# A change to a kernel

A Trainium2 kernel in raw Bass. Each change is traced through the code before it is run; then its result is given, and at the end why.

## The inputs

From the reference program:

~~~python
D_MODEL = 1024
BATCH = 1
SEQ = 512
DEPTH = 2
GRID_W = 64
CTX_LEN = 256
ROPE_THETA = 10000.0
EPS = 1e-6
NEG_INF = -1e30
Q_BLOCK = 128
D_FF = 4 * D_MODEL
MLA_HEADS = 8
MLA_NOPE = 64
MLA_ROPE = 32
MLA_V = 64
MLA_Q_RANK = 256
MLA_KV_RANK = 128
MLA_SCALE = (MLA_NOPE + MLA_ROPE) ** -0.5
DIFF_HEADS = 4
DIFF_HD = 64
DIFF_SCALE = DIFF_HD ** -0.5
GQA_HEADS = 8
GQA_KV_HEADS = 2
GQA_GROUP = GQA_HEADS // GQA_KV_HEADS
GQA_HD = 64
NA_HEADS = 8
NA_HD = 64
NA_WIN_ROWS = 8
NA_WIN_COLS = 16
NA_COL_CHUNK = 16
NA_COL_BAND = NA_COL_CHUNK + NA_WIN_COLS
HEAD_SCALE = GQA_HD ** -0.5
EVEN_SPLITS = (MLA_Q_RANK, MLA_KV_RANK, MLA_ROPE,
               DIFF_HEADS * 2 * DIFF_HD, DIFF_HEADS * 2 * DIFF_HD, DIFF_HEADS * 2 * DIFF_HD)
EVEN_IN = sum(EVEN_SPLITS)
EVEN_MIX = MLA_HEADS * MLA_V + DIFF_HEADS * 2 * DIFF_HD
ODD_IN = sum(ODD_SPLITS)
ODD_MIX = GQA_HEADS * GQA_HD + NA_HEADS * NA_HD
kernel_name = 'hybrid_flow_backbone'
_drawn_inputs = setup_inputs
def setup_inputs(seed: int = 0) -> dict:
    key = jax.random.key(seed)
    ks = jax.random.split(key, 22)
    n_even, n_odd = (DEPTH + 1) // 2, DEPTH // 2
    f32 = jnp.float32
    nrm = lambda k, shape: jax.random.normal(k, shape, f32)
    lin = lambda k, shape, fan_in: nrm(k, shape) * fan_in ** -0.5
    gain = lambda k, shape: 1.0 + 0.02 * nrm(k, shape)
    return {
        'x': nrm(ks[0], (BATCH, SEQ, D_MODEL)),
        'c': nrm(ks[1], (BATCH, D_MODEL)),
        'ctx': nrm(ks[2], (BATCH, CTX_LEN, D_MODEL)),
        'c_ctx': nrm(ks[3], (D_MODEL,)),
        'w_ada': lin(ks[4], (DEPTH, D_MODEL, 6 * D_MODEL), D_MODEL),
        'b_ada': 0.01 * nrm(ks[5], (DEPTH, 6 * D_MODEL)),
        'norm_g': gain(ks[6], (DEPTH, 4, D_MODEL)),
        'w_ff1': lin(ks[7], (DEPTH, D_MODEL, D_FF), D_MODEL),
        'w_ff2': lin(ks[8], (DEPTH, D_FF, D_MODEL), D_FF),
        'w_in_even': lin(ks[9], (n_even, D_MODEL, EVEN_IN), D_MODEL),
        'w_out_even': lin(ks[10], (n_even, EVEN_MIX, D_MODEL), EVEN_MIX),
        'mla_q_norm': gain(ks[11], (n_even, MLA_Q_RANK)),
        'mla_w_uq': lin(ks[12], (n_even, MLA_Q_RANK, MLA_HEADS * (MLA_NOPE + MLA_ROPE)), MLA_Q_RANK),
        'mla_kv_norm': gain(ks[13], (n_even, MLA_KV_RANK)),
        'mla_w_ukv': lin(ks[14], (n_even, MLA_KV_RANK, MLA_HEADS * (MLA_NOPE + MLA_V)), MLA_KV_RANK),
        'diff_lambda': 0.1 * nrm(ks[15], (n_even, 4, DIFF_HD)),
        'diff_subln': gain(ks[16], (n_even, 2 * DIFF_HD)),
        'w_in_odd': lin(ks[17], (n_odd, D_MODEL, ODD_IN), D_MODEL),
        'w_out_odd': lin(ks[18], (n_odd, ODD_MIX, D_MODEL), ODD_MIX),
        'gqa_qk_norm': gain(ks[19], (n_odd, 2, GQA_HD)),
        'na_rpb': 0.1 * nrm(ks[20], (n_odd, NA_HEADS, 2 * NA_WIN_ROWS - 1, 2 * NA_WIN_COLS - 1)),
    }
def setup_inputs(seed=0):
    import zlib
    import numpy as np
    out = dict(_drawn_inputs(seed))
    spreads = {}
    factors = {'b_ada': 2.724,
     'mla_q_norm': 8.0,
     'mla_kv_norm': 8.0,
     'diff_subln': 18.868,
     'gqa_qk_norm': 8.0,
     'na_rpb': 8.0}
    for name, (base, spread) in spreads.items():
        noise = np.random.default_rng([zlib.crc32(name.encode()), seed]).standard_normal(out[name].shape)
        drawn = base * np.exp(spread * noise) if base else spread * noise
        out[name] = __import__('jax').numpy.asarray(drawn.astype(out[name].dtype))
    for name, factor in factors.items():
        out[name] = (out[name] * factor).astype(out[name].dtype)
    return out
~~~

## The kernel

This version passes the check below. Parts that the changes do not touch are left out, as marked.

~~~python
from contextlib import ExitStack
import numpy as np
import concourse.bass as bass
from concourse import mybir
F32 = mybir.dt.float32
F32R = mybir.dt.float32r
BF16 = mybir.dt.bfloat16
I32 = mybir.dt.int32
ALU = mybir.AluOpType
ACT = mybir.ActivationFunctionType
AX = mybir.AxisListType
P = 128
D = 1024
KT = D // P
SEQ, CTX = 512, 256
TOK = SEQ + CTX
NT, NTL = TOK // P, SEQ // P
# ... lines 18 to 23 left out
UW = 256
# ... lines 25 to 45 left out
def odd_rounds():
    return ([("gqa", p, t, m) for p in range(4) for t in range(NTL) for m in range(2)]
# ... lines 48 to 59 left out
def build(nc, x, ctx, cols, rows, consts, tables, na_bias, w_ada, w_ada_t, w_ff1, w_ff2, w_in_even,
# ... lines 61 to 63 left out
    N_GQA, N_ODD = 32, len(rounds)
    N_GROUPS = N_GQA // 2 + N_ODD - N_GQA
# ... lines 66 to 87 left out
    with ExitStack() as stack:
        sem = lambda name: stack.enter_context(nc.semaphore(name))
        at = [1152]
        def place(name, shape, dt, offset=None):
            size = int(np.prod(shape[1:])) * (2 if dt == BF16 else 4)
            if offset is None:
                offset = at[0]
                at[0] += (size + 31) // 32 * 32
            return nc.alloc_sbuf_tensor_at(name, shape, dt, offset=offset)
        KB = 1024
# ... lines 98 to 100 left out
        H = at[0]
        h = place("h", [P, NT, D], F32)
        dq2 = place("dq2", [P, 8, TOK], F32R, H)
        A = at[0]
        ahi = place("ahi", [P, KT, TOK], F32R)
        alo = place("alo", [P, KT, TOK], F32R)
# ... lines 107 to 109 left out
        uhi = place("uhi", [P, KT, TOK], F32R)
        ulo = place("ulo", [P, KT, TOK], F32R)
        first_raw = [place(f"first_raw{i}", [P, KT, UW], F32, where)
                     for i, where in enumerate([C, C + 8 * KB, C + 16 * KB, C + 32 * KB, B, B + 8 * KB, B + 16 * KB])]
        prob_diff = place("prob_diff", [P, 3, 2, TOK], F32, A)
        prob = place("prob", [P, 4, TOK], F32, A + 12 * KB)
        mla_hi = place("mla_hi", [P, 4, TOK], F32R, A)
        qr_hi = place("qr_hi", [P, 2, TOK], F32R, A + 24 * KB)
        qr_lo = place("qr_lo", [P, 2, TOK], F32R, A + 30 * KB)
        qstage = place("qstage", [P, NT, UW], F32, A + 18 * KB)
        odiff = place("odiff", [P, NT, 512], F32, A + 36 * KB)
        slots = [place("pair_slots0", [P, 2, 4, TOK], F32R, 1152), place("pair_slots1", [P, 2, 4, TOK], F32R, H)]
        dkeys = place("dkeys", [P, 2, 2, 2, TOK], F32R, 1152 + 24 * KB)
        cqT = place("cqT", [P, 2, TOK], F32, B)
        ckvT = place("ckvT", [P, TOK], F32, B + 6 * KB)
# ... lines 125 to 128 left out
        dk_hi = place("dk_hi", [P, 4, TOK], F32R, C + 10 * KB)
        dk_lo = place("dk_lo", [P, 4, TOK], F32R, C + 34 * KB)
        dif_hi = place("dif_hi", [P, 4, TOK], F32R, C + 10 * KB)
        dif_lo = place("dif_lo", [P, 4, TOK], F32R, C + 22 * KB)
        mla_lo = place("mla_lo", [P, 4, TOK], F32R, C + 34 * KB)
        dv = place("dv", [P, NT, 512], F32, C + 22 * KB)
        gkhi = place("gkhi", [P, 2, TOK], F32R, B)
        gklo = place("gklo", [P, 2, TOK], F32R, B + 6 * KB)
        gq2 = place("gq2", [P, 8, SEQ], F32R, C)
        gv = place("gv", [P, NT, P], F32, C + 44 * KB)
        nq = place("nq", [P, 4, SEQ], F32, C + 16 * KB)
        nkT = place("nkT", [P, 4, TOK], F32, C + 32 * KB)
# ... lines 141 to 146 stand in the diff
        na_lo = place("na_lo", [P, 4, SEQ], F32R, B + 16 * KB)
        G = at[0]
        gate = place("gate", [P, 2, D], F32)
        silu_rows = place("silu_rows", [P, 2, D], F32, G)
# ... lines 151 to 153 left out
        relu = place("relu", [P, 2, TOK], F32)
        rsq = place("rsq", [P, 2, TOK], F32)
# ... lines 156 to 160 left out
        nvc = place("nvc", [P, 2, 512], F32, G)
# ... lines 162 to 167 left out
        krs = place("krs", [64, TOK], F32R)
# ... lines 169 to 175 left out
        tabs = place("tabs", [P, NTL, T_END], F32)
# ... lines 177 to 206 left out
        bank = lambda b, n=512, rows=P: ps[0:rows, 512 * b:512 * b + n]
# ... lines 208 to 221 left out
        s_g = sem("product_done")
# ... lines 223 to 228 left out
        s_m1 = sem("odd_max_done")
        s_e1 = sem("odd_exp_done")
# ... lines 231 to 243 left out
        s_gf = sem("product_copied")
# ... lines 245 to 248 left out
        s_xn = sem("normed")
# ... lines 250 to 286 left out
        tg_index = {}
# ... lines 288 to 309 left out
        norm_groups("pre10", NTL)
# ... lines 311 to 339 left out
        def wait_groups_before(eng, n):
            for mine in (True, False):
                last = [i for i in range(n) if copied_by_scalar(i) == mine]
                if last:
                    wait_group_copied(eng, last[-1])
        def span(s):
            return slice(0, SEQ) if s == 0 else slice(SEQ, TOK)
        def tiles(s):
            return range(0, NTL) if s == 0 else range(NTL, NT)
# ... lines 349 to 352 left out
        def norm_rows(tag, t):
            if tag == "pre00":
                return h[:, t, :]
            return xn[:, t - NTL if tag == "pre10" and t >= NTL else t, :]
# ... lines 357 to 360 left out
        W_OUT1 = W_IN1 + 9
        W_FF1 = W_OUT1 + 4
        G_IN0 = 0
        G_QR = G_IN0 + 8 * NT
# ... lines 365 to 368 left out
        turned_spans = {"nq": [slice(0, SEQ)], "nk": [slice(0, TOK // 2), slice(TOK // 2, TOK)]}
        in1_tiles = [NTL if k == "gq" else 2 * len(turned_spans[k]) if k in turned_spans else NT for k in ODD_KINDS]
        G_OUT1 = G_IN1 + sum(in1_tiles)
        G_END = G_OUT1 + 4 * NTL
# ... lines 373 to 394 left out
        for post, nt in (("post00", NT), ("post01", NT), ("post10", NTL), ("post11", NTL)):
# ... lines 396 to 419 left out
        for tag, layer in (("gate00", 0), ("gate01", 0), ("gate10", 1), ("gate11", 1)):
# ... lines 421 to 424 left out
            return [(k, s) for s in range(2) for k in range(KT)]
        def group_bank(name):
            n = tg_index[name]
            if name[0] in PRODUCTS_END:
# ... lines 429 to 435 stand in the diff
            if i < N_DIFF:
                return [prob_diff[:, i % 3, m, :] for m in range(2)]
            return [prob[:, (i + 2) % 4, :]]
        def even_keys(t):
            return [(0, SEQ), (SEQ, TOK)] if t < NTL else [(SEQ, TOK)]
        def even_ktiles(t):
            return list(range(NT)) if t < NTL else list(range(NTL, NT))
# ... lines 443 to 449 left out
                return slice(0, QH) if m == 0 else slice(0, P)
            if kind == "nope":
                return slice(64 * m, 64 * m + 64)
            return slice(NOPE, QH) if m == 0 else slice(0, ROPE)
# ... lines 454 to 460 stand in the diff
                return pT1[:, i % 4, :]
            return pT1_pair[:, (i - N_GQA) % 3, :]
        def odd_value_of(i):
            return i // 2 if i < N_GQA else N_GQA // 2 + i - N_GQA
        def odd_values_before_copy(i):
            if i < N_GQA:
                return odd_value_of(i - 4) + 1 if i >= 4 else 0
            return odd_value_of(max(i - 3, {N_GQA: 29}.get(i, 31))) + 1
        def odd_transposes_before_exp(i):
            return max(0, i - 3) if i < N_GQA else i - 2
        def odd_output(v, part):
            if v < N_GQA // 2:
                _, p, t, _ = rounds[2 * v]
                return (gqa_hi, gqa_lo)[part][:, p, P * t:P * t + P], None
            _, p, j, _ = rounds[v + N_GQA // 2]
# ... lines 476 to 482 left out
        def hidden_spans(layer, m):
            if layer == 1:
                return [slice(0, SEQ)]
            return [slice(0, SEQ), slice(SEQ, TOK)] if m < 2 else [slice(0, TOK // 2), slice(TOK // 2, TOK)]
        block = stack.enter_context(nc.Block())
        @block.sync
        def _(sp):
# ... lines 490 to 493 left out
            def load_h(batches):
                for b in batches:
                    src = x[0, 2 * P * b:2 * P * b + 2 * P] if b < NTL // 2 else ctx[0]
                    sp.dma_start(h[:, 2 * b:2 * b + 2, :], src.rearrange("(t p) d -> p t d", p=P)).then_inc(s_x[b], 16)
            load_h(range(NTL // 2))
# ... lines 499 to 510 left out
            def band_moves():
                sp.wait_ge(s_gf, G_OUT1)
# ... lines 513 to 519 left out
            def diff_keys(hd):
                for s in (0, 1):
                    for f in range(2):
                        wait_group_copied(sp, tg_index["in0", 4 + hd // 2, f, s])
# ... lines 524 to 546 left out
            def attention_moves():
                sp.wait_ge(s_g, G_QR - NT)
                diff_keys(0)
                sp.wait_ge(s_g, G_QR)
                sp.wait_ge(s_lo, W_OUT0)
                sp.wait_ge(s_ada, 4 * ADA_EARLY)
                wait_group_copied(sp, tg_index["in0", 1, 1, 0])
                wait_group_copied(sp, tg_index["in0", 1, 1, 1])
# ... lines 555 to 641 left out
            sp.wait_ge(s_out, 16 * NTL)
# ... lines 643 to 650 left out
        def _(pe):
            def transposes(name, parts):
                wait_group_copied(pe, tg_index[name] - 4)
# ... lines 654 to 657 left out
            def norm_transposes(tag, k, s):
# ... lines 659 to 661 left out
                if tag in PRODUCTS_END and s == 0 and k < 4:
                    pe.wait_ge(s_gf, PRODUCTS_END[tag] - 3 + k)
# ... lines 664 to 694 left out
            def normed(part, k, a):
                return (ahi, alo)[part][:, k, a]
            def first_products(w, g0, act, nt, order=range(KT)):
                def product(k, s):
# ... lines 699 to 701 left out
                    for t in tiles(s):
# ... lines 703 to 705 left out
                        if k == order[0] and g >= 4:
                            pe.wait_ge(s_gf, g - 3)
# ... lines 708 to 710 left out
                        if k == order[-1]:
                            last.then_inc(s_g, 1)
# ... lines 713 to 721 left out
            def three_pass(dst, lhs, rhs, first, last):
                pe.matmul(dst, lhs[0], rhs[0], start=first, stop=False)
                pe.matmul(dst, lhs[0], rhs[1], start=False, stop=False)
                return pe.matmul(dst, lhs[1], rhs[0], start=False, stop=last)
# ... lines 726 to 746 left out
            def even_attention(tail):
# ... lines 748 to 775 left out
                def probs_t(i):
                    pe.wait_ge(s_pn, i + 1)
                    if i >= 1:
                        pe.wait_ge(s_pta, i)
                        pe.wait_ge(s_ptb, i)
                    src = even_probs(i)[0]
                    n, other = even_split(i)
                    for k in range(n + other):
                        dst = bank(4)[:, P * k:P * k + P] if k < n else bank(5)[:, P * (k - n):P * (k - n) + P]
                        last = pe.transpose(dst, src[:, P * k:P * k + P], ident)
                    last.then_inc(s_t, 1)
                def values(i):
# ... lines 788 to 794 left out
                    for j, k in enumerate(ktiles):
                        cols_ = slice(P * j, P * j + P)
                        first, end = j == 0, j == len(ktiles) - 1
                        if kind == "diff":
                            last = pe.matmul(bank(6, P), pT[:, i % 4, cols_], dv[:, k, P * hd:P * hd + P],
                                             start=first, stop=end)
                            continue
# ... lines 802 to 806 left out
                for i in range(N_EVEN + 5):
                    if i < N_EVEN:
                        scores(i, 0)
                    if 3 <= i < N_EVEN + 3:
                        probs_t(i - 3)
# ... lines 812 to 816 left out
                    if i == 4:
                        pe.wait_ge(s_gf, G_OUT0)
# ... lines 819 to 824 left out
            def odd_attention(tail):
                def scores(i):
# ... lines 827 to 831 left out
                    if kind == "gqa":
                        for a, b in ((0, SEQ), (SEQ, TOK)):
# ... lines 834 to 836 left out
                    else:
                        kb = BAND_START[t]
                        for part in range(2):
                            for m_ in range(2):
                                rows_ = slice(64 * m_, 64 * m_ + 64)
                                keys = (nkT[rows_, p, 0:SEQ].rearrange("p (r c) -> p r c", c=GRID_W)[:, :, kb:kb + BAND]
                                        if part == 0 else nkT[rows_, p, SEQ:TOK])
# ... lines 844 to 846 left out
                def probs_t(i):
                    pe.wait_ge(s_n1, i + 1)
                    if i >= 1:
                        pe.wait_ge(s_ca1, i)
                        pe.wait_ge(s_cb1, i)
                    parts = odd_probs(i)
                    for b in range(2):
                        src, c0, n = (parts[0], 384 * b, 3) if len(parts) == 1 else (parts[b], 0, 4)
                        for k in range(n):
                            last = pe.transpose(bank(4 + b)[:, P * k:P * k + P], src[:, c0 + P * k:c0 + P * k + P], ident)
                    last.then_inc(s_t1, 1)
                def values(v):
                    first = 2 * v if v < N_GQA // 2 else v + N_GQA // 2
                    kind, p, t, _ = rounds[first]
# ... lines 861 to 866 stand in the diff
                        pe.wait_ge(s_band, 16 * 32)
                    n = NT if kind == "gqa" else 4
                    for k in range(n):
                        for m in range(2):
                            rows_ = slice(64 * m, 64 * m + 64)
# ... lines 872 to 874 left out
                            else:
                                c0 = P * p + 64 * m
                                val = nvb[:, t, k, c0:c0 + 64] if k < 2 else nvc[:, k - 2, c0:c0 + 64]
# ... lines 878 to 880 left out
                    last.then_inc(s_v1, 1)
                for i in range(N_ODD + 5):
                    turned_first = 4 <= i < N_GQA and i % 2 == 0 or N_GQA <= i < N_GQA + 3
                    if turned_first:
# ... lines 885 to 891 stand in the diff
                    if i in tail:
                        tail[i]()
            def wait_split_activations(tag, k, s):
                if tag in TS:
                    pe.wait_ge(s_tlo, TS[tag] + KT * s + k + 1)
                else:
                    wait_group_copied(pe, tg_index[tag, k, s])
            def product_tile(w, g, act, t):
                if g >= 4:
# ... lines 901 to 907 stand in the diff
                nt = NT if layer == 0 else NTL
                f1_base = 0 if layer == 0 else 32
                f2_base = 0 if layer == 0 else 8 * 2 * NT
                def first_hidden(w):
                    tag = f"pre{layer}1"
                    def product(k, s):
                        wait_weights(w, k)
                        a = norm_span(tag, s)
                        for mt in range(2):
                            c0 = 512 * (4 + 2 * mt) + a.start
                            last = three_pass(ps[:, c0:c0 + a.stop - a.start],
# ... lines 919 to 940 left out
                def down(c_par, wpos, wdyn, mdone, mdyn, g0, gdyn, first=False):
                    pe.wait_ge(s_ulo, mdone + mdyn)
                    for half in range(2):
# ... lines 944 to 947 left out
                        for t in range(nt):
# ... lines 949 to 952 left out
                            for k in range(4):
                                u = 4 * c_par + k
                                last = three_pass(bank(g % 4), (uhi[:, u, a], ulo[:, u, a]),
                                                  (hi[:, k, :], lo[:, k, :]), k == 0, k == 3)
                            last.then_inc(s_f2, 1)
                def last_down(w, g0):
                    parts = [[m[w_ % 2][:, :, :].rearrange("p k n -> p (k n)").rearrange("p (k n) -> p k n", n=512)
                              for m in (whi, wlo)] for w_ in (w, w + 1)]
                    for i, (t, half) in enumerate(last_halves(nt)):
# ... lines 962 to 966 left out
                        for k in range(4):
                            last = three_pass(bank(g % 4), (uhi[:, 4 + k, a], ulo[:, 4 + k, a]),
# ... lines 969 to 1008 left out
            def turn_first(k, s):
                n = tg_index["pre00", k, s]
# ... lines 1011 to 1016 left out
            def first_unit(k, s):
# ... lines 1018 to 1021 left out
                for t in tiles(s):
                    a = slice(P * t, P * t + P)
                    last = three_pass(bank(product_bank(G_IN0 + t), UW), (ahi[:, k, a], alo[:, k, a]),
                                      (whi[0][:, k, :], wlo[0][:, k, :]), k == 0, k == KT - 1)
                    if k == KT - 1:
                        last.then_inc(s_g, 1)
# ... lines 1028 to 1063 left out
            def turned_products(w, g, spans):
                for f in range(2):
                    for tokens in spans:
                        pe.wait_ge(s_gf, g - 3)
                        rows_ = slice(P * f, P * f + P)
                        for k in range(KT):
                            last = three_pass(bank(g % 4, tokens.stop - tokens.start),
                                              (whi[w % 2][:, k, rows_], wlo[w % 2][:, k, rows_]),
                                              (ahi[:, k, tokens], alo[:, k, tokens]), k == 0, k == KT - 1)
                        last.then_inc(s_g, 1)
                        g += 1
            def input_projection(layer, w0, g):
                n_units = 8 if layer == 0 else 9
                for u in range(n_units):
                    w = w0 + u
                    nt = NT if layer == 0 else in1_tiles[u]
                    if u == 0:
                        opening() if layer == 0 else norm_phase("pre10", first_products(w, g, normed, nt), False)
                        g += nt
                        continue
# ... lines 1084 to 1086 left out
                    if layer == 1 and ODD_KINDS[u] in turned_spans:
                        turned_products(w, g, turned_spans[ODD_KINDS[u]])
                        g += nt
                        if u in turned_two_later:
                            in_groups(1, turned_two_later[u])
                        continue
                    for t in range(nt):
# ... lines 1094 to 1100 stand in the diff
                    elif u in turned_two_later:
                        in_groups(1, turned_two_later[u])
                in_groups(layer, n_units - 1)
            input_projection(0, W_IN0, G_IN0)
            pe.wait_ge(s_mlaw, 32)
            wait_group_copied(pe, tg_index["in0", 0, 1, 0])
            wait_group_copied(pe, tg_index["in0", 0, 1, 1])
            g = G_QR
            for t in range(NT):
                pe.wait_ge(s_gf, g - 3)
# ... lines 1111 to 1113 left out
                last.then_inc(s_g, 1)
                g += 1
            wait_groups_before(pe, tg_index["in0", 5, 1, 1] + 1)
            pe.wait_ge(s_gf, G_V)
            def latent_values(t):
                g = G_V + t
                pe.wait_ge(s_gf, g - 1)
                pe.matmul(bank(6 + g % 2), ckvT[:, P * t:P * t + P], wukv[:, MLA_H * NOPE:],
                          start=True, stop=True).then_inc(s_g, 1)
# ... lines 1123 to 1132 left out
            def output_projection(layer, w0, g):
                nt = NT if layer == 0 else NTL
# ... lines 1135 to 1151 left out
                for t in range(nt):
                    product_tile(w0 + 1, g, act, t)
                    g += 1
                gate_rows(f"gate{layer}0", layer)
                for t in range(nt):
                    for u in (2, 3):
                        if t == 0:
                            pe.wait_ge(s_lo, w0 + u + 1)
                        product_tile(w0 + u, g, act, t)
                        g += 1
            output_projection(0, W_OUT0, G_OUT0)
# ... lines 1163 to 1170 stand in the diff
                def run():
                    pe.wait_ge(s_e1, N_ODD)
                    pe.wait_ge(s_l1, N_GQA // 2)
                    out1_product(k, 0)
                return run
            odd_attention({N_ODD + j: early_out1(j) for j in range(3)})
            output_projection(1, W_OUT1, G_OUT1)
            wait_groups_before(pe, tg_index["gate10", 0, 1] + 1)
# ... lines 1179 to 1193 left out
        def group_out(name):
            tag = name[0]
            if tag in TS:
# ... lines 1197 to 1201 left out
                return (tmp[:, tg_index[name] % 4, 0:n], scl[:, layer, sub, k, stream:stream + 1],
# ... lines 1203 to 1218 left out
        def unit_end(w):
            if W_IN0 <= w < W_OUT0:
                return s_g, G_IN0 + NT * (w - W_IN0 + 1)
            if w in (W_OUT0 + 2, W_OUT0 + 3):
                return s_g, G_OUT0 + 4 * NT - 1 + (w - W_OUT0 - 2)
            if W_OUT0 <= w < W_FF0:
                return s_g, G_OUT0 + NT * (w - W_OUT0 + 1)
            if W_IN1 <= w < W_OUT1:
                return s_g, G_IN1 + sum(in1_tiles[:w - W_IN1 + 1])
            if w in (W_OUT1 + 2, W_OUT1 + 3):
                return s_g, G_OUT1 + 4 * NTL - 1 + (w - W_OUT1 - 2)
            if W_OUT1 <= w < W_FF1:
                return s_g, G_OUT1 + NTL * (w - W_OUT1 + 1)
            layer, w0 = (0, W_FF0) if w < W_IN1 else (1, W_FF1)
            q = w - w0
            nt = NT if layer == 0 else NTL
# ... lines 1235 to 1243 left out
        def steps_of_ff(layer):
            return (NT, 0, 0) if layer == 0 else (NTL, 32, 16 * NT)
        @block.scalar
        def _(act):
            ac = [0]
            def split_hi(w, dyn=0, dyn_end=0, dyn_raw=0):
# ... lines 1250 to 1254 left out
                act.activation(whi[w % 2][:, :, :], raw[r % 2][:, :, :], ACT.Copy).then_inc(s_hi, 1)
            def split_hi_quarter(w, j):
# ... lines 1257 to 1260 left out
                ins = act.activation(whi[w % 2][:, 2 * j:2 * j + 2, :], raw[r % 2][:, 2 * j:2 * j + 2, :], ACT.Copy)
                ins.then_inc(s_hi_part, 1) if j < 3 else ins.then_inc(s_hi, 1)
            def split_hi_part(w, j):
# ... lines 1264 to 1268 left out
                ins = act.activation(whi[w % 2][:, 2 * j:2 * j + 2, :], raw[r % 2][:, 2 * j:2 * j + 2, :], ACT.Copy)
# ... lines 1270 to 1286 left out
            def normalize(pre, ready, tiles_):
                act.wait_ge(s_rstd, NORM_READY[pre] + ready)
                for t in tiles_:
                    act.activation(norm_rows(pre, t), h[:, t, :], ACT.Copy,
# ... lines 1291 to 1304 left out
            def out_boundary(layer, g2):
                post, pre = f"post{layer}0", f"pre{layer}1"
                nt = NT if layer == 0 else NTL
                w = W_FF0 if layer == 0 else W_FF1
                def post_tile(t, j):
                    g = g2 + 2 * t + j - 1
                    act.wait_ge(s_g, g + 1)
# ... lines 1312 to 1332 left out
            def ff_boundary(layer, f2_last):
                post, pre = f"post{layer}1", next_norm[f"post{layer}1"]
                nt = NT if layer == 0 else NTL
# ... lines 1336 to 1351 left out
            def copy_group(name):
                n = tg_index[name]
# ... lines 1354 to 1356 left out
                if is_split_group(name):
# ... lines 1358 to 1360 left out
                    if stacked:
                        act.activation(hi[0:64], src[0:64], ACT.Copy, scale=scale)
                        act.activation(other[64:P], src[64:P], ACT.Copy, scale=scale).then_inc(s_hq, 1)
                    else:
                        act.activation(hi, src, ACT.Copy, scale=scale).then_inc(s_hq, 1)
# ... lines 1366 to 1370 left out
                elif scale is not None:
                    ins = act.activation(dst, src, ACT.Copy, scale=scale)
                else:
                    ins = act.activation(dst, src, ACT.Copy)
                ins.then_inc(s_tga, 1)
            def split_groups(tag, s, at_step=None):
                def hi(k):
                    n = tg_index[tag, k, s]
                    wait_group_copied(act, n)
                    a = norm_span(tag, s)
                    act.activation(ahi[:, k, a], tmp[:, n % 4, 0:a.stop - a.start], ACT.Copy).then_inc(s_thi, 1)
                for k in range(KT + 1):
                    if k == 1 and s == 0:
                        hi(0)
                    if k < KT and copied_by_scalar(tg_index[tag, k, s]):
# ... lines 1386 to 1392 left out
            def context_slices(slices):
                a = norm_span("pre10", 1)
                for k in slices:
                    n = tg_index["pre10", k, 1]
# ... lines 1397 to 1399 left out
                    act.activation(ahi[:, k, a], tmp[:, n % 4, 0:a.stop - a.start], ACT.Copy).then_inc(s_thi, 1)
            def side_copy(job):
# ... lines 1402 to 1404 left out
                if kind == "qr":
                    a_ = span(t)
                    act.activation(qr_hi[:, a, a_], bank(7, a_.stop - a_.start), ACT.Copy,
                                   scale=MLA_SCALE).then_inc(s_jobh, 1)
                elif kind == "dif":
                    a_ = span(t)
                    act.activation(dif_hi[:, a, a_], bank(7, a_.stop - a_.start), ACT.Copy,
                                   scale=subc[:, 0:1]).then_inc(s_jobh, 1)
                else:
                    a_ = span(t)
                    part = 0 if kind == "pq" else 2
                    for m_ in range(2):
                        rows_ = head_rows(m_, "nope")
                        last = act.activation(slots[a % 2][rows_, m_, part, a_], bank(7, a_.stop - a_.start)[rows_],
                                              ACT.Copy, scale=MLA_SCALE if kind == "pq" else 1.0)
                    last.then_inc(s_jobh, 1)
            def input_projection(layer, w0, g):
                n_units = 8 if layer == 0 else 9
                groups_of = inproj0 if layer == 0 else inproj1
                for u in range(n_units):
                    if layer == 0 and 1 <= u < n_units - 1:
                        split_hi(w0 + u + 1)
                    if layer == 0 and u >= 2 and groups_of[u - 2]:
                        act.wait_ge(s_tg, tg_index[("in0", u - 2) + groups_of[u - 2][-1]] + 1)
                    if (layer, u) == (1, 1):
                        normalize("pre10", 2, (4, 5))
                    if (layer, u) == (1, 2):
                        act.wait_ge(s_sums, 1)
                        context_slices(range(4))
                    if layer == 1 and u in (4, 7, 8):
# ... lines 1435 to 1440 stand in the diff
                            if u < 2:
                                width = UW if u == 0 else P
                                square_sum((("cq", "ckv")[u], t), src[:, 0:width], 8 * u + t, junk2)
                            width = 160 if u == 1 else UW
                            dst = (stage[:, u % 2, t, 0:width] if u < 6 else
                                   dv[:, t, UW * (u - 6):UW * (u - 6) + UW])
                            act.activation(dst, src[:, 0:width], ACT.Copy).then_inc(s_gf, 1)
                        else:
                            kind = ODD_KINDS[u]
                            if kind == "gkv":
                                act.activation(stage[:, stage_slot(1, u), t, :].rearrange("p (g d c) -> p g d c", g=2, d=2),
                                               src[:, 0:P].rearrange("p (g c) -> p g c", g=2).unsqueeze(2)
                                               .broadcast_to([P, 2, 2, 64]), ACT.Copy)
                                act.activation(gv[:, t, :], src[:, P:UW], ACT.Copy).then_inc(s_gf, 1)
                            elif kind in turned_spans:
# ... lines 1456 to 1459 left out
                                if kind == "nq":
                                    act.activation(nq[:, e, :].rearrange("p (j r c) -> p r j c", j=CHUNKS, r=ROWS),
                                                   src.rearrange("p (r j c) -> p r j c", j=CHUNKS, r=ROWS), ACT.Copy,
                                                   scale=HEAD_SCALE).then_inc(s_gf, 1)
                                else:
                                    act.activation(nkT[:, e, tokens], src, ACT.Copy).then_inc(s_gf, 1)
                            else:
                                dst = (nvc[:, t - NTL, UW * ODD_PART[u]:UW * ODD_PART[u] + UW]
                                       if kind == "nv" and t >= NTL else stage[:, stage_slot(1, u), t, :])
                                act.activation(dst, src, ACT.Copy).then_inc(s_gf, 1)
# ... lines 1470 to 1481 left out
            def even_attention():
                def probs_b(i):
                    act.wait_ge(s_t, i + 1)
                    if i >= 4:
                        act.wait_ge(s_pv, even_value_of(i - 4) + 1)
                    n, other = even_split(i)
                    act.activation(pT[:, i % 4, P * n:P * (n + other)], bank(5, P * other), ACT.Copy).then_inc(s_ptb, 1)
# ... lines 1489 to 1504 left out
                def output_hi(i):
# ... lines 1506 to 1508 left out
                    act.activation(mla_hi[:, p, P * t:P * t + P], bank(6, P), ACT.Copy).then_inc(s_oh, 1)
                def latent_values(t):
                    g = G_V + t
                    act.wait_ge(s_g, g + 1)
                    act.activation(vmla[:, t, :], bank(6 + g % 2), ACT.Copy).then_inc(s_gf, 1)
                for i in range(N_EVEN + 5):
                    if i - 1 in jobs:
                        side_copy(jobs[i - 1])
                    if N_DIFF <= i < N_EVEN + 3:
                        probs_b(i - 3)
                    if i < N_EVEN:
                        exponentials(i, 0)
                    if 3 <= i < N_DIFF:
                        probs_b(i - 3)
# ... lines 1523 to 1533 left out
            def odd_attention():
                def probs_b(i):
                    act.wait_ge(s_t1, i + 1)
                    if odd_values_before_copy(i):
                        act.wait_ge(s_v1, odd_values_before_copy(i))
                    n = 384 if rounds[i][0] == "gqa" else 512
                    act.activation(odd_probs_t(i)[:, n:2 * n], bank(5, n), ACT.Copy).then_inc(s_cb1, 1)
                def exponentials(i):
# ... lines 1542 to 1544 left out
                    parts = odd_probs(i)
                    n = parts[0].shape[1]
                    for m, dst in enumerate(parts):
                        c = 2 * (i % 4) + m
                        b0 = 1024 * (i % 2) + 512 * m
# ... lines 1550 to 1555 stand in the diff
                    act.activation(dst, odd_output_bank(v, shape), ACT.Copy).then_inc(s_h1, 1)
# ... lines 1557 to 1566 stand in the diff
                nt = NT if layer == 0 else NTL
                def product(g, t, u):
                    act.wait_ge(s_g, g + 1)
                    act.activation(xn[:, t, UW * u:UW * u + UW], bank(g % 4, UW), ACT.Copy).then_inc(s_gf, 1)
                for u in range(2):
                    split_hi(w0 + u + 1)
                    for t in range(nt):
                        product(g0 + nt * u + t, t, u)
                        if u == 1:
                            act.wait_ge(s_gf, g0 + nt * u + t + 1)
# ... lines 1577 to 1584 left out
            def ff(layer):
                nt, f1b, f2b = steps_of_ff(layer)
                w0 = W_FF0 if layer == 0 else W_FF1
                width = TOK if layer == 0 else SEQ
                per = 2 * nt
                def hidden(m, dyn, free):
# ... lines 1591 to 1595 left out
                    if len(hidden_spans(layer, m)) == 2 and m >= 2:
                        dst = dst.rearrange("p (s n) -> p s n", s=2)
                        src = ps[:, b:b + 1024].rearrange("p (s n) -> p s n", s=2)[:, :, 0:TOK // 2]
# ... lines 1599 to 1602 left out
                    act.activation(uhi[:, m % 8, 0:width], rsq[:, m % 2, 0:width], ACT.Copy).then_inc(s_uhi, 1)
# ... lines 1604 to 1633 left out
            def modulation_rows(j):
                act.wait_ge(s_adap, j + 1)
                act.activation(modrow[j % 2][:, :], bank(7 - j % 2, UW), ACT.Copy).then_inc(s_modrow, 1)
            def first_group(k, s):
                n = tg_index["pre00", k, s]
# ... lines 1639 to 1645 left out
                act.activation(ahi[:, k, a], tmp[:, n % 4, 0:a.stop - a.start], ACT.Copy).then_inc(s_thi, 1)
            def opening():
                for t in range(NTL):
# ... lines 1649 to 1652 left out
                for j in range(1, KT):
                    modulation_rows(j)
                    first_group(j - 1, 0)
                    if j in (3, 4):
                        first_square(NTL + j - 3)
# ... lines 1658 to 1664 left out
            input_projection(0, W_IN0, G_IN0)
            for t in range(NT):
                g = G_QR + t
                act.wait_ge(s_g, g + 1)
                act.activation(qstage[:, t, :], bank(g % 4, UW), ACT.Copy).then_inc(s_gf, 1)
# ... lines 1670 to 1674 left out
            output_projection(1, W_OUT1, G_OUT1)
            ff(1)
        @block.gpsimd
        def _(pool):
# ... lines 1679 to 1693 left out
            pool.wait_ge(s_xn, NTL)
            normalize_first(3, (4, 5))
            pool.wait_ge(s_g, G_QR)
# ... lines 1697 to 1720 left out
        def _(dve):
# ... lines 1722 to 1847 left out
            def gate_product(post, t, j, g):
                dve.wait_ge(s_sq, sq_index[post, t, j] + 1)
                dve.wait_ge(s_gf, g)
                c0 = 512 + UW * (j - 1)
                dve.tensor_tensor(xn[:, t, c0:c0 + UW], bank(g % 4, UW), gate_of(post, t)[:, c0:c0 + UW],
                                  ALU.mult).then_inc(s_gf, 1)
# ... lines 1854 to 1873 left out
            def out_boundary(layer, g2):
# ... lines 1875 to 1877 left out
                wait_groups_before(dve, tg_index["gate" + post[4:], 1 - layer, 1] + 1)
# ... lines 1879 to 1885 left out
                def settled(t):
                    dve.wait_ge(s_gated, gated[0])
                    dve.wait_ge(s_gf, g2 + 2 * t + 2)
# ... lines 1889 to 2047 left out
            def process_even(u):
                dve.wait_ge(s_gf, G_IN0 + NT * (u + 1))
# ... lines 2050 to 2062 left out
            def process_odd(u):
                kind = ODD_KINDS[u]
                nt = in1_tiles[u]
                dve.wait_ge(s_gf, G_IN1 + sum(in1_tiles[:u + 1]))
# ... lines 2067 to 2149 left out
            def even_attention():
# ... lines 2151 to 2158 left out
                def inverses(i):
                    s = first_score(i)
                    c = s % 4
                    if i < N_DIFF:
                        dve.wait_ge(s_ex, s + 2)
                        link(dve.reciprocal(diff_rinv[:, 2 * i:2 * i + 2], rsum[:, c:c + 2]))
                        dve.tensor_scalar(ratio[:, i % 4:i % 4 + 1], diff_rinv[:, 2 * i + 1:2 * i + 2], neglam[:, :],
                                          rsum[:, c:c + 1], ALU.mult, ALU.mult).then_inc(s_ri, 1)
                    else:
                        dve.wait_ge(s_ex, s + 1)
                        dve.reciprocal(rinv[:, c:c + 1], rsum[:, c:c + 1]).then_inc(s_ri, 1)
# ... lines 2170 to 2191 left out
                for i in range(N_EVEN + 5):
# ... lines 2193 to 2198 left out
                    if 1 <= i <= N_EVEN:
                        inverses(i - 1)
                    if i < NTL:
                        mla_rope(qstage[:, i, :], i, MLA_H)
                        if i == NTL - 1:
# ... lines 2204 to 2217 left out
            def odd_attention():
                def maxima(i):
# ... lines 2220 to 2223 left out
                    if kind == "gqa":
                        dve.tensor_reduce(nmax1[:, c:c + 1], ps[:, b0:b0 + TOK], AX.X, ALU.max,
# ... lines 2226 to 2233 left out
                    dve.wait_ge(s_bias, i - N_GQA + 1)
                    dve.tensor_reduce(nmax1[:, c:c + 2], both, AX.X, ALU.max, negate=True).then_inc(s_m1, 1)
                def inverses(i):
                    dve.wait_ge(s_e1, i + 1)
                    c = 2 * (i % 4)
                    n = len(odd_probs(i))
                    dve.reciprocal(rinv1[:, c:c + n], rsum1[:, c:c + n]).then_inc(s_i1, 1)
# ... lines 2241 to 2245 left out
                    dve.tensor_copy(odd_probs_t(i)[:, 0:n], bank(4, n)).then_inc(s_ca1, 1)
                def output_lo(v):
                    dve.wait_ge(s_h1, v + 1)
                    hi, shape = odd_output(v, 0)
# ... lines 2250 to 2261 stand in the diff
                    if 5 <= i and (i - 5 >= N_GQA or i % 2 == 0):
                        output_lo(odd_value_of(i - 5))
                    if i == N_ODD - 1:
                        split_lo(W_OUT1)
            def output_projection(layer, w0, g0):
                nt = NT if layer == 0 else NTL
                split_lo(w0 + 1)
                split_lo(w0 + 2)
                dve.wait_ge(s_g, g0 + nt)
# ... lines 2271 to 2276 left out
            def ff(layer):
                nt, f1b, f2b = steps_of_ff(layer)
                w0 = W_FF0 if layer == 0 else W_FF1
                width = TOK if layer == 0 else SEQ
# ... lines 2281 to 2349 left out
                def gate_copies():
# ... lines 2351 to 2353 left out
                    wait_groups_before(dve, tg_index[f"gate{layer}1", streams[layer][-1], 1] + 1)
# ... lines 2355 to 2438 left out
            dve.wait_ge(s_gf, G_QR + NT)
# ... lines 2440 to 2522 left out
~~~

## The check

Each version is built for the chip and then run in the instruction-level simulator with its race detector on. The run must end, and the outputs must be finite and agree with the reference within bounds. A version can fail by a data race, a semaphore race, a deadlock, NaN or inf, wrong values, a read of memory that it has not written, or a refusal by the build. The simulator fills memory that was never written with NaN and refuses most reads of bytes that still belong to an earlier tile. The race detector takes semaphore waits and drains, with what follows from them, as order. Queue order serves between TensorE's matmuls and transposes, except in the row-tile case below; on another engine it does not order a compute instruction's write after an earlier compute instruction's read, whatever the distance. It also counts as data races, when nothing orders them, two engines on one PSUM bank and 32-partition quadrant, reads included; two matmuls from different row tiles of one tiling mode into one bank and quadrant; and two Pool instructions in which different Q7 cores both read or both write the same 16 partitions, the cores being counted from each operand's start partition. A wait on an engine's compute instruction covers its earlier compute instructions. Most reads of SBUF or PSUM bytes last written under another tensor's name are refused, padding included.

## Change 1, to the kernel above

~~~diff
--- before.py
+++ after.py
@@ -141,6 +141,7 @@
         nvb = place("nvb", [P, CHUNKS, 2, 512], F32, A + 16 * KB)
         prob1 = place("prob1", [P, 4, TOK], F32, A + 36 * KB)
         prob1_pair = place("prob1_pair", [P, 3, 2, 512], F32, A + 36 * KB)
+        prob1_first = place("prob1_first", [P, TOK], F32, H + 20 * KB)
         gqa_hi = place("gqa_hi", [P, 4, SEQ], F32R, C + 24 * KB)
         gqa_lo = place("gqa_lo", [P, 4, SEQ], F32R, H + 16 * KB)
         na_hi = place("na_hi", [P, 4, SEQ], F32R, A + 8 * KB)
@@ -429,7 +430,9 @@
                 return (PRODUCTS_END[name[0]] + n - tg_index[name[0], 0, 0]) % 4
             return 4 + (n % 2 if name[0] == "pre00" else n % 4)
         def product_bank(g):
-            return g + 2 if G_IN0 + NTL <= g < G_IN0 + NT else g % 4
+            if G_IN0 + NTL <= g < G_IN0 + NT:
+                return 6 + g - G_IN0 - NTL
+            return 6 + g - G_OUT1 + 2 if G_OUT1 - 2 <= g < G_OUT1 else g % 4
         def first_score(i):
             return 2 * i if i < N_DIFF else S_DIFF + i - N_DIFF
         def even_probs(i):
@@ -454,7 +457,7 @@
         def odd_probs(i):
             kind, p, t, m = rounds[i]
             if kind == "gqa":
-                return [prob1[:, i % 4, :]]
+                return [prob1[:, i % 4, :] if i else prob1_first[:, :]]
             return [prob1_pair[:, (i - N_GQA) % 3, m_, :] for m_ in range(2)]
         def odd_probs_t(i):
             if rounds[i][0] == "gqa":
@@ -861,6 +864,8 @@
                     done = first + 2 if kind == "gqa" else first + 1
                     pe.wait_ge(s_ca1, done)
                     pe.wait_ge(s_cb1, done)
+                    if v == 0:
+                        pe.wait_ge(s_gf, G_OUT1)
                     if v >= 2:
                         pe.wait_ge(s_l1, v - 1)
                     if first == N_GQA:
@@ -885,7 +890,11 @@
                         probs_t(i - 3)
                     if i < N_ODD:
                         scores(i)
-                    if 3 <= i < N_ODD + 3 and not turned_first:
+                    if i == 1:
+                        product_tile(W_OUT1 - 1, G_OUT1 - 1, normed, NT - 1)
+                    if i == 2:
+                        probs_t(0)
+                    if 4 <= i < N_ODD + 3 and not turned_first:
                         probs_t(i - 3)
                     if 4 <= i < N_ODD + 4 and (i - 4 >= N_GQA or i % 2 == 1):
                         values(odd_value_of(i - 4))
@@ -901,7 +910,7 @@
                     pe.wait_ge(s_gf, g - 3)
                 a = slice(P * t, P * t + P)
                 for k in range(KT):
-                    last = three_pass(bank(g % 4, UW), (act(0, k, a), act(1, k, a)),
+                    last = three_pass(bank(product_bank(g), UW), (act(0, k, a), act(1, k, a)),
                                       (whi[w % 2][:, k, :], wlo[w % 2][:, k, :]), k == 0, k == KT - 1)
                 last.then_inc(s_g, 1)
             def ff(layer, w0):
@@ -1094,7 +1103,10 @@
                         if (layer, u) == (1, 2) and t >= 2:
                             for k in range(4 * t - 8, 4 * t - 4):
                                 norm_transposes("pre10", k, 1)
-                        product_tile(w, g, normed, t)
+                        if g == G_OUT1 - 2:
+                            wait_groups_before(pe, tg_index["in1", 4, 1, 1] + 1)
+                        if g < G_OUT1 - 1 or layer == 0:
+                            product_tile(w, g, normed, t)
                         g += 1
                     if layer == 0:
                         in_groups(0, u - 1)
@@ -1163,8 +1175,7 @@
             wait_groups_before(pe, tg_index["gate00", 1, 1] + 1)
             ff(0, W_FF0)
             input_projection(1, W_IN1, G_IN1)
-            wait_groups_before(pe, tg_index["in1", 4, 1, 1] + 1)
-            pe.wait_ge(s_gf, G_OUT1)
+            pe.wait_ge(s_gf, G_OUT1 - 2)
             out1_act = lambda part, k, a: ((gqa_hi, gqa_lo), (na_hi, na_lo))[k // 4][part][:, k % 4, a]
             out1_product = first_products(W_OUT1, G_OUT1, out1_act, NTL)
             def early_out1(k):
@@ -1435,6 +1446,8 @@
                         before = {4: 0, 7: 2, 8: 4}[u]
                         act.wait_ge(s_tg, tg_index[("in1", before) + groups_of[before][-1]] + 1)
                     for t in range(NT if layer == 0 else in1_tiles[u]):
+                        if g == G_OUT1 - 1:
+                            continue
                         act.wait_ge(s_g, g + 1)
                         src = bank(product_bank(g), UW)
                         if layer == 0:
@@ -1550,6 +1563,10 @@
                         last = act.activation(dst, ps[:, b0:b0 + n], ACT.Exp, bias=nmax1[:, c:c + 1], scale=1.0,
                                               accum_out=rsum1[:, c:c + 1])
                     last.then_inc(s_e1, 1)
+                def last_value_tile():
+                    g = G_OUT1 - 1
+                    act.wait_ge(s_g, g + 1)
+                    act.activation(nvc[:, NT - 1 - NTL, UW:2 * UW], bank(product_bank(g), UW), ACT.Copy).then_inc(s_gf, 1)
                 def output_hi(v):
                     act.wait_ge(s_v1, v + 1)
                     dst, shape = odd_output(v, 0)
@@ -1557,10 +1574,14 @@
                 for i in range(N_ODD + 5):
                     if i == N_ODD - 2:
                         split_hi(W_OUT1)
-                    if 3 <= i < N_ODD + 3:
+                    if i == 2:
+                        probs_b(0)
+                    if 4 <= i < N_ODD + 3:
                         probs_b(i - 3)
                     if i < N_ODD:
                         exponentials(i)
+                    if i == 1:
+                        last_value_tile()
                     if 4 <= i < N_ODD + 4 and (i - 4 >= N_GQA or i % 2 == 1):
                         output_hi(odd_value_of(i - 4))
             def output_projection(layer, w0, g0):
@@ -2250,12 +2271,14 @@
                     dve.tensor_tensor(odd_output(v, 1)[0], odd_output_bank(v, shape), hi.bitcast(F32),
                                       ALU.subtract).then_inc(s_l1, 1)
                 for i in range(N_ODD + 5):
-                    copied_first = 4 <= i < N_GQA and i % 2 == 0 or N_GQA <= i < N_GQA + 3
+                    copied_first = i == 3 or 4 <= i < N_GQA and i % 2 == 0 or N_GQA <= i < N_GQA + 3
+                    if i == 2:
+                        inverses(1)
                     if copied_first:
                         probs_a(i - 3)
                     if i < N_ODD:
                         maxima(i)
-                    if 1 <= i <= N_ODD:
+                    if 1 <= i <= N_ODD and i != 2:
                         inverses(i - 1)
                     if 3 <= i < N_ODD + 3 and not copied_first:
                         probs_a(i - 3)
~~~

### Trace

**Step 1. The hunks in order.**
- `prob1_first`: a new name, [P, TOK] F32, 3 KiB at H + 20 KB.
- `product_bank`: g = G_OUT1-2 goes to bank 6 and g = G_OUT1-1 to bank 7. The in0 context tiles keep banks 6 and 7.
- `odd_probs`: round 0 uses `prob1_first`. Rounds 1 to 31 still use `prob1[:, i % 4]`.
- PE `values`: v == 0 also waits for `s_gf` >= G_OUT1.
- PE odd loop: `product_tile(W_OUT1 - 1, G_OUT1 - 1, normed, NT - 1)` after scores(1), and probs_t(0) after scores(2).
- `product_tile`: its bank comes from `product_bank(g)`.
- PE input projection: a group wait before g = G_OUT1-2, and the last tile is skipped. The wait before attention falls from G_OUT1 to G_OUT1-2.
- ACT: the last copy is skipped in the loop and done in `last_value_tile` after exponentials(1). probs_b(0) moves to i = 2.
- DVE: inverses(1) comes before maxima(2), and probs_a(0) before maxima(3).

**Step 2. Space and bytes at H.** `prob1_first` takes H + 20 KB to H + 23 KB, inside `h` (6 × 4 KiB = 24 KiB), so nothing grows. Those bytes are part of h tile 5, a context tile. `gqa_lo` (H + 16 to 24 KB) covers them at p = 2 and 3. Is the first read under the new name a read of its own bytes? exponentials(0) writes all 768 columns, and the transposes of round 0 follow through `s_n1`. The first `gqa_lo` write with p = 2 is at v = 8, long after probs_t(0). The name is sound.

**Step 3. PSUM bank 6 and bank 7.** Turned groups use `4 + n % 4`, so both banks may still hold group data. PE waits for those groups' copies through ("in1", 4, 1, 1) before g = G_OUT1-2. Could that wait hang? The ACT lines that copy the groups (1470 to 1481) are left out. ACT's unit 8 only waits for `s_tg` of the unit-4 groups in printed lines, so their placement stays unknown and no fault can be taken from it. During attention the scores use banks 0 to 3 (`1024 * (i % 2)`), the transposes banks 4 and 5, and the values another bank or banks. The new `s_gf` >= G_OUT1 before v == 0 orders the value matmuls after ACT has read banks 6 and 7. That closes the PSUM side.

**Step 4. Scores without the last copy.** PE now enters attention at `s_gf` >= G_OUT1-2. Banks 0 to 3 last held products up to G_OUT1-3, whose copies are counted in G_OUT1-2. scores(0) and scores(1) therefore overwrite drained banks. Their operands do not come from the two late value tiles.

**Step 5. Weights of the late product.** `unit_end(W_OUT1 - 1)` gives (s_g, G_OUT1), so a reuse of that slot waits until the late product has signalled. W_OUT1 has the other parity. This holds.

**Step 6. Activations of the late product.** With act = `normed` and t = 5, a = 640:768, and the matmuls read `ahi[:, k, 640:768]` and `alo[:, k, 640:768]` for k = 0 to 7. Layout: `ahi` starts at A and takes 8 × 768 × 4 = 24,576 bytes, which is 24 KiB. `alo` follows at A + 24 KB and ends at A + 48 KB, with each k taking 3 KiB. What is now written over these bytes before the product finishes?
- `nvb` at A + 16 KB: the band moves wait for `sp.wait_ge(s_gf, G_OUT1)`, which comes after ACT's copy of the product. Ordered.
- `na_hi` is written by far later rounds. Ordered.
- `prob1` at A + 36 KB: slot j is A + 36 + 3j KB, exactly `alo[:, 4 + j, :]`. Round 0 would hit k = 4, and `prob1_first` takes it away. Round 1 writes `prob1[:, 1, :]`, A + 39 KB to A + 42 KB, which is `alo[:, 5, :]`, columns 640 to 768 included.

**Step 7. Is exponentials(1) ordered after the product?** PE order at i = 1: scores(1), then `product_tile(...)`, whose k = 5 matmuls read `alo[:, 5, 640:768]` through `lhs[1]`, then `last.then_inc(s_g, 1)`. ACT order at i = 1: exponentials(1), then `last_value_tile()`, whose `act.wait_ge(s_g, g + 1)` is the first printed ACT wait for that product. The wait therefore stands behind the exponential. exponentials(1) depends on DVE maxima(1), which depends on scores(1), which sits before the product on PE. A wait on scores(1) covers earlier PE work, not the product behind it.

Could the left-out lines 1542 to 1544 close it? They are unchanged. `odd_transposes_before_exp(1)` is max(0, -2) = 0, so that helper asks for no transpose. Even a larger transpose count could not be met, because the first transposes are now issued at i = 2, behind the product. Before the change no `normed` product was left once attention began, so those lines had no reason to wait for one. No printed edge joins the product to the exponential.

**Step 8. Size of the window.** The late product is 24 matmuls of 256 columns, starting when scores(1) ends. The exponential follows one DVE reduction. Whatever the timing, the write after the read on another engine has no semaphore between them. If the write lands first, the low part of k = 5 also becomes probabilities and the values go wrong, but the unordered pair itself is what the detector reports.

**Step 9. The remaining rounds.** exponentials(2) writes slot 2 (`alo` k = 6) and follows `last_value_tile` in ACT's queue, after its wait for `s_g`. It is ordered, so only round 1 is exposed.

**Step 10. Deadlock check of the new order.** ACT at i = 1 waits for the product, which PE reaches without needing more than `s_gf` >= G_OUT1-4. At i = 2, DVE inverses(1) waits for exponentials(1), already issued. PE probs_t(0) waits for `s_n1` >= 1, from inverses(0) and the normalising step. ACT probs_b(0) waits for `s_t1` >= 1, which PE raises after scores(2), needing at most exponentials(0). probs_t(1) at i = 4 needs probs_a(0) and probs_b(0), issued at DVE i = 3 and ACT i = 2. There is no cycle in printed lines. Whether DVE waits for `s_gf` >= G_OUT1 before attention through `process_odd(8)` lies in left-out callers; value units appear to need no such processing.

**Step 11. Weighing.** The firmest fault is ACT's round-1 exponential into `prob1[:, 1, :]` against TensorE's read of `alo[:, 5, 640:768]`. It is unordered on every schedule. An unseen group copy or DVE wait could turn this into a hang, but nothing printed shows that. The forecast is a data race in SBUF at the start of odd attention.

Verdict before the run: it fails with a data race (chance of passing: 7 in 100).

### Result

The version failed with a data race.

~~~text
RaceCondition: Single-core race (core 0)
WRITE(prob1_98) without proper synchronization with prior op READ(alo_58) which is PE instruction #6816, but this WRITE is only synchronized with PE instructions through #6798.
Prior Instruction I-7186 :  PE Matmult out=[dt.float32@ps_set+3584:[[4096, 128], [1, 256]]] in=[dt.float32r@whi0_52_set+1280:[[2048, 128], [1, 256]], dt.float32r@alo_58_set+4480:[[6144, 128], [1, 128]]] start_tensor_calc=False stop_tensor_calc=False tile_size=(128, 128) tile_position=(0, 0) 
Current Instruction I-11428 : ACT Activation wait:S[odd_max_done]>=2 out=[dt.float32@prob1_98_set+768:[[3072, 128], [1, 768]], dt.float32@cha_147_set+2:[[24, 128], [1, 1]]] in=[dt.float32@ps_set+1024:[[4096, 128], [1, 768]], dt.float32@chv_145_set+2:[[24, 128], [1, 1]], 1, 0] func=ActivationFunctionType.Exp  update:S[odd_exp_done]++1
~~~

## Trying a fix

Steps 6 and 7 found this fault. The WRITE, I-11428, is exponentials(1) into `prob1[:, 1, :]` (element 768), waiting only for odd_max_done >= 2. The READ, #6816, is the late product's `alo` k = 5 matmul (element 4480 = 5 × 768 + 640). ACT's synchronization stops at #6798.

~~~diff
--- before.py
+++ after.py
@@ -1579,8 +1579,8 @@
                     if 4 <= i < N_ODD + 3:
                         probs_b(i - 3)
+                    if i == 1:
+                        last_value_tile()
                     if i < N_ODD:
                         exponentials(i)
-                    if i == 1:
-                        last_value_tile()
                     if 4 <= i < N_ODD + 4 and (i - 4 >= N_GQA or i % 2 == 1):
                         output_hi(odd_value_of(i - 4))
~~~

`last_value_tile` waits for `s_g` >= G_OUT1, the completion of all 24 late matmuls, so exponentials(1) and every later probability write now follow their reads. PE issues that product without needing `s_e1` of round 1, so no printed cycle arises. That odd_max_done reached 2 before the last copy suggests DVE does not wait for G_OUT1. The remaining risk is a second fault among left-out waits or in the moved transposes and copies of round 0. Chance of passing: 85 in 100.

The patched version passed the check.

The run confirms the cure in the simulator; the patched version was not run on a chip. ACT now waits for the late product before exponentials(1), and needs that order as long as round 1 writes over `alo` k = 5. The patch gives up the overlap of this exponential with the product and puts the copy in front of it. PE still enters attention before the last value tile.

## Why change 1 failed

The rule is the check's: on another engine, a write after an earlier read needs a semaphore wait that reaches the read. Before the change, PE issued the product ahead of scores(0), and ACT waited for it in its last copy ahead of attention; either gave that order. The change moved both behind the start of attention, and ACT's wait behind exponentials(1). A chip is exposed too: the Trainium skill's architecture overview calls unsynchronised access to one memory by two engines a real hazard. Whether the write would land first is not run.

The trace in hindsight. The forecast before the first run was right, and by the true cause. Steps 6 and 7 decided it, and the message confirms the pair of accesses and the missing order.

Step 10 is false in "without needing more than `s_gf` >= G_OUT1-4". That is the product tile's own wait; PE has already passed `pe.wait_ge(s_gf, G_OUT1 - 2)`. ACT supplies that count before attention, so no cycle follows.

Step 7 is also false in "Even a larger transpose count could not be met". No printed line makes probs_t(0) wait for exponentials(1), so a wait on ACT for one transpose could be met, and it would have ordered the exponential after the product. The failing version has no such wait.

Step 10's "needing at most exponentials(0)" for scores(2) rested on left-out lines. Steps 3 and 10 left the group copies and DVE's waits open. The patched version, which changes only the order of two calls on ACT, passed, so neither hangs in the simulator.

To carry over. When a product is moved later, past the start of a phase that reuses its operands' bytes, list every write to those bytes and check that each is ordered after the product itself, through its own wait or one ahead of it in its queue, not just after the instruction issued before the product; freeing the first slot does not free the second.
